# One transformer layer: attention and pooling mixer, routed experts, gated embedding

A Trainium2 kernel in Tile, and a series of changes to it. Each change is traced through the code, then its result is given.

The kernel takes 256 tokens of width 1024 through a mixing stage, top-two routing over 32 experts with gathered rows, and a gated embedding; a dense loop is defined for routing that exceeds the slots. Expert weights stream in pairs: load_pair pops region tags from queue, nc.sync loads them, and the tags go back to the tail of queue. For a pair, gate_up accumulates gate and up products of two experts in four 32-partition strips of one PSUM bank, hidden applies Silu, and down transposes the result and multiplies by the down weights. Every region tag holds one tile at a time, PSUM tags "acc" and "t" have two slots and "b" four, and a tile keeps its slot until its last reader is done. Dependencies between tiles order the engines, and the lists in todo place the group work between the matmuls of each pair.

## The inputs

The reference program's inputs, by name, type and shape:

~~~text
x: float32 [1, 256, 1024]
p: float32 [1, 1, 256, 256]
g_mix: float32 [1, 1024]
w_in: float32 [1, 1024, 2056]
b_f: float32 [1, 8]
w_pool: float32 [1, 4, 128, 128]
s_pool: float32 [1, 512]
w_out: float32 [1, 1024, 1024]
g_ffn: float32 [1, 1024]
w_grp: float32 [1, 1024, 4]
b_grp: float32 [1, 4]
w_rt: float32 [1, 1024, 32]
b_rt: float32 [1, 32]
w_e_gate: float32 [1, 4, 8, 1024, 512]
w_e_up: float32 [1, 4, 8, 1024, 512]
w_e_down: float32 [1, 4, 8, 512, 1024]
g_ple: float32 [1, 1024]
w_ple_gate: float32 [1, 1024, 1024]
w_ple_proj: float32 [1, 256, 1024]
g_final: float32 [1024]
~~~

## The kernel

This version passes the check below. Parts that the changes do not touch are left out, as marked.

~~~python
from contextlib import ExitStack
import concourse.bass as bass
import concourse.tile as tile
from concourse import mybir
from concourse.masks import make_identity
from concourse._compat import with_exitstack
F32 = mybir.dt.float32
F32R = mybir.dt.float32r
BF = mybir.dt.bfloat16
I32 = mybir.dt.int32
U32 = mybir.dt.uint32
AF = mybir.ActivationFunctionType
ALU = mybir.AluOpType
AX = mybir.AxisListType
PSUM = bass.MemoryType.PSUM
NEG = -1.0e30
EPS = 1e-6
WINDOWS = (2, 4, 8, 16)
RAW = -27.0 / 1024.0
@with_exitstack
def layer_kernel(ctx, tc, x, p, g_mix, w_in, b_f, w_pool, s_pool, w_out, g_ffn, w_grp, b_grp,
                 w_rt, b_rt, w_e_gate, w_e_up, w_e_down, g_ple, w_ple_gate, w_ple_proj, g_final, out):
    nc = tc.nc
    T, D = 256, 1024
    HD = 64
    NE, CAP, GCAP = 32, 32, 128
    NP, NQ = NE // 2, NE // 4
    const = ctx.enter_context(tc.tile_pool(name="const", bufs=1))
    big = ctx.enter_context(tc.tile_pool(name="big", bufs=1))
    wk = ctx.enter_context(tc.tile_pool(name="wk", bufs=1))
    st = ctx.enter_context(tc.tile_pool(name="st", bufs=1))
    psA = ctx.enter_context(tc.tile_pool(name="psA", bufs=2, space=PSUM))
    psB = ctx.enter_context(tc.tile_pool(name="psB", bufs=4, space=PSUM))
    def acc(name):
        return psA.tile([128, 512], F32, tag="acc", name=name)
    def tb_(name):
        return psA.tile([128, 512], F32, tag="t", name=name)
    def bankB(name):
        return psB.tile([128, 512], F32, tag="b", name=name)
    def region(i, name, dt=F32):
        return big.tile([128, 2048], dt, tag=f"R{i}", name=name)
    def halves(ids, name, rows):
        ts = [big.tile([128, 1024], F32, tag=f"R{i}", name=f"{name}{z}")
              .rearrange("p (k c) -> p k c", k=rows // 2) for z, i in enumerate(ids)]
        return ts, lambda r: ts[r // (rows // 2)][:, r % (rows // 2), :]
    def quarter(i, name, dt=F32):
        return big.tile([128, 1024], dt, tag=f"Q{i}", name=name)
    X = big.tile([128, 2, D], F32, tag="X", name="X")
    x_v = x[0].rearrange("(b p) d -> p b d", p=128)
    win_v = w_in[0].rearrange("(p k) c -> p k c", k=8)
    def by_cols(i, name, c0):
        ws = []
        for ch in range(2):
            w = region(i + ch, f"{name}{ch}").rearrange("p (k c) -> p k c", k=8)
            nc.sync.dma_start(w, win_v[:, :, c0 + 256 * ch:c0 + 256 * ch + 256])
            ws.append(w)
        return ws
    w_v = [t for kh in range(2) for t in halves((f"{8 + kh}a", f"{8 + kh}b"), f"w_v{kh}", 4)[0]]
    def load_v(k2):
        nc.sync.dma_start(w_v[k2], win_v[:, 2 * k2:2 * k2 + 2, 1536:2048])
    gm = const.tile([128, 8], F32, name="gm")
# ... lines 62 to 71 left out
    rows = const.tile([1, 44], F32, name="rows")
# ... lines 73 to 76 left out
    BD = region(7, "BD")
# ... lines 78 to 80 left out
    gf = const.tile([128, 8], F32, name="gf")
    nc.sync.dma_start(gf, g_ffn[0].rearrange("(p k) -> p k", k=8))
    gfn = const.tile([128, 2, 4], F32, name="gfn")
    nc.sync.dma_start(gfn, g_ffn[0].rearrange("(h p k) -> p h k", h=2, k=4))
    gp = const.tile([128, 4, 2], F32, name="gp")
    nc.sync.dma_start(gp, g_ple[0].rearrange("(q p k) -> p q k", q=4, k=2))
    wr = const.tile([128, 2, 4, 36], F32, tag="wr", name="wr")
# ... lines 88 to 96 left out
    ident = const.tile([128, 128], F32, name="ident")
    make_identity(nc, ident)
    ones = const.tile([128, 128], F32, name="ones")
    nc.gpsimd.memset(ones, 1.0)
    def rsqrt_steps(dst, sa, sb, name, raw=False):
        t = st.tile([128, 3], F32, tag="rs", bufs=3, name=name)
# ... lines 103 to 122 left out
    def run(*steps):
        steps = list(steps)
        while steps:
            steps = [g for g in steps if next(g, run) is not run]
    def rsqrt(*args):
        run(rsqrt_steps(*args))
    def sumsq(dst, src, name):
        junk = wk.tile([128, src.shape[1]], BF, tag="b", bufs=2, name=name)
        return nc.scalar.activation(junk, src, AF.Square, scale=D ** -0.5, accum_out=dst)
# ... lines 132 to 145 left out
    POOL_ORDER = (3, 2, 1, 0)
# ... lines 147 to 153 left out
    def split_upto(n):
        while nsplit[0] < min(n, len(pieces)):
            i = nsplit[0]
            nm, src = pieces[i]
            ready[nm] = split(region(2 + i % 3, "sp_" + nm, F32R), src, 2 if i == 0 else 1)
            nsplit[0] += 1
    ident_bf = const.tile([128, 128], BF, tag="bf0", name="ident_bf")
    nc.gpsimd.tensor_copy(ident_bf, ident)
    triu = const.tile([128, 128], F32, tag="triu", name="triu")
    nc.gpsimd.affine_select(triu, ones, pattern=[[1, 128]], compare_op=ALU.is_ge, fill=0.0,
                            base=0, channel_multiplier=-1)
    negm = const.tile([128, 128], BF, tag="bf1", name="negm")
# ... lines 166 to 169 left out
    rsel = const.tile([128, 4], F32, name="rsel")
    for s in range(4):
        nc.vector.tensor_reduce(rsel[:, s:s + 1], id4[:, :, s, :], axis=AX.XY, op=ALU.add)
    rone = const.tile([128, 1], F32, name="rone")
    nc.vector.tensor_add(rone, rsel[:, 1:2], rsel[:, 3:4])
    hsel = const.tile([128, 2, 4], F32, name="hsel")
    hone = const.tile([128, 2], F32, name="hone")
# ... lines 177 to 181 left out
    iou = const.tile([128, 32], U32, name="iou")
    nc.gpsimd.iota(iou, pattern=[[1, 32]], base=0, channel_multiplier=0)
    slot1 = const.tile([128, 32], F32, name="slot1")
    nc.gpsimd.iota(slot1, pattern=[[1, 32]], base=1, channel_multiplier=0,
                   allow_small_or_imprecise_dtypes=True)
    grev = const.tile([128, 4], F32, name="grev")
# ... lines 188 to 190 left out
    tok = const.tile([128, 2], F32, name="tok")
    nc.gpsimd.iota(tok, pattern=[[128, 2]], base=0, channel_multiplier=1,
                   allow_small_or_imprecise_dtypes=True)
    past = const.tile([128, 1], F32, name="past")
    nc.gpsimd.iota(past, pattern=[[0, 1]], base=2 * T, channel_multiplier=1,
                   allow_small_or_imprecise_dtypes=True)
    ramp = const.tile([128, 4, 16], F32, tag="ramp", name="ramp")
# ... lines 198 to 209 left out
    def x_transposes(tb, kh):
        pt = (tb_ if kh else acc)(f"at{tb}{kh}")
        for k4 in range(4):
            nc.tensor.transpose(pt[:, k4 * 128:(k4 + 1) * 128], X[:, tb, 4 * kh + k4::8], ident)
        return pt.rearrange("p (k t) -> p k t", k=4), wk.tile([128, 4, 128], F32, tag="a", bufs=3, name=f"a32{tb}{kh}")
    def x_gain(ats, tb, kh):
        pt, a32 = ats[tb, kh]
        nc.vector.tensor_tensor(a32, pt, gm[:, 4 * kh:4 * kh + 4, None].to_broadcast([128, 4, 128]), op=ALU.mult)
    def x_split(ats, tb, kh, eng=nc.vector):
        r = (slice(None), slice(4 * kh, 4 * kh + 4), slice(tb * 128, (tb + 1) * 128))
        nc.scalar.copy(aTh[r], ats[tb, kh][1])
        eng.tensor_tensor(aTl[r], ats[tb, kh][1], aTh[r].bitcast(F32), op=ALU.subtract)
    def mm3(o, l, r, first, last):
        for i, (a, b) in enumerate(((l[0], r[0]), (l[0], r[1]), (l[1], r[0]))):
            nc.tensor.matmul(o, lhsT=a, rhs=b, start=first and i == 0, stop=last and i == 2)
    ps_v = [bankB(f"ps_v{tb}") for tb in range(2)]
    def v_step(k2, tb):
        wh, wl = ready[f"v{k2}"]
        ts = slice(tb * 128, (tb + 1) * 128)
        for kk in range(2):
            k = 2 * k2 + kk
            mm3(ps_v[tb], (aTh[:, k, ts], aTl[:, k, ts]), (wh[:, kk, :], wl[:, kk, :]), k == 0, k == 7)
# ... lines 232 to 250 left out
    r1 = const.tile([128, 2], F32, name="r1")
    ss1 = st.tile([128, 2], F32, name="ss1")
# ... lines 253 to 265 left out
    V = big.tile([128, 1024], F32, tag="R5a", name="V").rearrange("p (b c) -> p b c", b=2)
    U = big.tile([128, 1024], F32, tag="R5b", name="U").rearrange("p (m t) -> p m t", m=4)
# ... lines 268 to 277 left out
    dg = wk.tile([128, 2, 128], F32, tag="k", bufs=3, name="dg")
    for tb in range(2):
        nc.vector.tensor_scalar(dg[:, tb, :], ident, r1[:, tb:tb + 1], None, op0=ALU.mult)
    fT = wk.tile([16, T], F32, tag="k", bufs=3, name="fT")
    nc.vector.tensor_copy(fT, psf[0:16, :T])
    bB = const.tile([128, 44], F32, name="bB")
    nc.vector.tensor_copy(bB, psb[:, :44])
    QK = region(6, "QK").rearrange("p (z m t) -> p z m t", z=2, m=4)
    qT, kT = QK[:, 0], QK[:, 1]
    def feature_block(nm, m):
        ps = bankB(f"ps_{nm}{m}")
        wh, wl = ready[f"{nm}{m}"]
# ... lines 290 to 293 left out
    def evacuate(ps, dst, m, scl=1.0):
        nc.vector.scalar_tensor_tensor(dst[:, m, :], ps[:, :T], scl, rB, op0=ALU.mult, op1=ALU.mult)
# ... lines 296 to 308 left out
    def pool_map(g):
        ps = bankB(f"ps_y{g}")
        nc.tensor.matmul(ps[:, :T], lhsT=wpl[:, g, :], rhs=U[:, g, :], start=True, stop=True)
        nc.scalar.activation(cTh[0][:, g, :], ps[:, :T], AF.Copy, scale=sp[:, g:g + 1])
        nc.vector.scalar_tensor_tensor(cTl[0][:, g, :], ps[:, :T], sp[:, g:g + 1],
                                       cTh[0][:, g, :].bitcast(F32), op0=ALU.mult, op1=ALU.subtract)
# ... lines 315 to 320 left out
    rB = wk.tile([128, T], F32, tag="k", bufs=3, name="rB")
    nc.vector.tensor_copy(rB, psr[:, :T])
    sp = const.tile([128, 4], F32, name="sp")
# ... lines 324 to 327 left out
    LF = wk.tile([128, 2, 4, 32], F32, tag="k", bufs=3, name="LF")
    nc.gpsimd.memset(LF, 0.0)
    warm = st.tile([1, 1], F32, name="warm")
# ... lines 331 to 335 left out
    fz = st.tile([128, 2, 8], F32, name="fz")
# ... lines 337 to 339 left out
    fe = st.tile([128, 2, 8], F32, name="fe")
    nc.vector.scalar_tensor_tensor(fe, fz, -1.0, fz, op0=ALU.mult, op1=ALU.min)
    fm = st.tile([128, 2, 8], F32, name="fm")
# ... lines 343 to 364 left out
    chi = wk.tile([128, T], F32R, tag="k", bufs=3, name="chi")
# ... lines 366 to 369 left out
    def bias_rows(name, tag, hi, lo, one):
        c = wk.tile([128, T], F32R, tag=tag, name=name)
        nc.vector.tensor_scalar(cpart, clo, lo, one, op0=ALU.mult, op1=ALU.add)
        nc.vector.scalar_tensor_tensor(c, chi, hi, cpart, op0=ALU.mult, op1=ALU.add)
        return c
# ... lines 375 to 382 left out
    def scores(hp):
        S = [acc(f"S{2 * hp + s}") for s in range(2)]
# ... lines 385 to 398 left out
        for s in range(2):
            nmx = st.tile([128, 2], F32, tag="nmx", bufs=4, name=f"nmx{2 * hp + s}")
# ... lines 401 to 403 left out
        for s in range(2):
            Pm = wk.tile([128, 384], F32, tag="a", bufs=3, name=f"P{2 * hp + s}")
            rsum = st.tile([128, 2], F32, tag="rsum", bufs=4, name=f"rsum{2 * hp + s}")
# ... lines 407 to 412 left out
        for s in range(2):
            Pm = Ps[s]
            rinv = st.tile([128, 2], F32, tag="rinv", bufs=4, name=f"rinv{2 * hp + s}")
# ... lines 416 to 419 left out
    def p_transposes(hp, Ps):
        pts = []
        for s in range(2):
# ... lines 423 to 425 left out
            PT = wk.tile([128, 384], F32, tag="b", bufs=2, name=f"PT{2 * hp + s}")
# ... lines 427 to 429 left out
    def values(hp, pts):
        if hp == 0:
            cTl.append(big.tile([128, 1024], F32R, tag="R5b", name="cTl1").rearrange("p (m t) -> p m t", m=4))
# ... lines 433 to 462 left out
    PT_ = p_transposes(0, Ps)
    for hp in range(1, 4):
# ... lines 465 to 467 left out
        PT_ = p_transposes(hp, Ps)
# ... lines 469 to 475 left out
    ones_bf = const.tile([128, 128], BF, tag="bf0", name="ones_bf")
    nc.gpsimd.tensor_copy(ones_bf, ones)
    triu_bf = const.tile([128, 128], BF, tag="bf1", name="triu_bf")
    nc.gpsimd.tensor_copy(triu_bf, triu)
    ss2 = st.tile([128, 2, 2], F32, name="ss2")
    r2 = const.tile([128, 2], F32, name="r2")
    L = st.tile([128, 2, 36], F32, name="L")
    gmx = st.tile([128, 2], F32, name="gmx")
    goh = st.tile([128, 2, 4], F32, name="goh")
    gfi = st.tile([128, 2], F32, name="gfi")
    ML = st.tile([128, 2, 32], F32, tag="ML", name="ML")
    tv = st.tile([128, 2, 8], F32, name="tv")
    ti = st.tile([128, 2, 8], U32, name="ti")
    oh = st.tile([128, 2, 2, 32], BF, name="oh")
    sel = st.tile([128, 2, 32], F32, name="sel")
    oq0 = wk.tile([128, 2, 128], F32, tag="c0", name="oq0")
    orr0 = wk.tile([128, 2, 128], F32, tag="c1", name="or0")
    selr = st.tile([128, 4], F32, name="selr")
    tTs, psls, pcss, g0 = {}, {}, {}, {}
    def chunk(tb, dh, k):
        return X[:, tb, dh * 512 + k:(dh + 1) * 512:4]
    def add_mixed(tb, dh, eng=nc.vector):
        xs = X[:, tb, dh * 512:(dh + 1) * 512]
        eng.tensor_tensor(xs, xs, po[2 * tb + dh], op=ALU.add)
    def square_half(tb, dh):
        sumsq(ss2[:, tb, dh:dh + 1], X[:, tb, dh * 512:(dh + 1) * 512], f"sq2{tb}{dh}")
    def half_transposes(tb, dh):
# ... lines 503 to 507 left out
        nc.scalar.copy(tTs[tb][:, dh], pt.rearrange("p (k t) -> p k t", k=4))
    def half_logits(tb, dh, ks=range(4)):
        if tb not in psls:
            psls[tb] = acc(f"ps_l{tb}")
        for k in ks:
            nc.tensor.matmul(psls[tb][:, 0:36], lhsT=tTs[tb][:, dh, k, :], rhs=wr[:, dh, k, :],
                             start=dh == 0 and k == 0, stop=dh == 1 and k == 3)
    def norm2(tb):
        return rsqrt_steps(r2[:, tb:tb + 1], ss2[:, tb, 0:1], ss2[:, tb, 1:2], f"r2{tb}")
# ... lines 517 to 528 left out
    def choose_experts(tb):
        nc.vector.max(tv[:, tb, :], ML[:, tb, :])
        nc.vector.max_index(ti[:, tb, :], tv[:, tb, :], ML[:, tb, :])
        nc.vector.tensor_tensor(oh[:, tb], ti[:, tb, 0:2, None].to_broadcast([128, 2, 32]),
                                iou[:, None, :].to_broadcast([128, 2, 32]), op=ALU.is_equal)
    def count(tb):
        pcs = pcss[tb] = acc(f"ps_cs{tb}")
        parts = [(triu_bf, tb)] + ([(ones_bf, 0)] if tb else [])
        for n, (l, b) in enumerate(parts):
            for j in range(2):
                nc.tensor.matmul(pcs[:, 0:32], lhsT=l, rhs=oh[:, b, j, :], start=n == 0 and j == 0,
                                 stop=n == len(parts) - 1 and j == 1)
    def first_slots(tb):
        e4 = lambda t: t.rearrange("p (e s) -> p e s", e=4)
        nc.vector.tensor_add(sel[:, tb, :], oh[:, tb, 0, :], oh[:, tb, 1, :])
        yield
        nc.vector.tensor_scalar(selr, sel[:, tb, 0:4], r2[:, tb:tb + 1], None, op0=ALU.mult)
        yield
        nc.vector.tensor_tensor(e4(oq0[:, tb, :]), pcss[tb][:, 0:4, None].to_broadcast([128, 4, 32]),
                                slot1[:, None, :].to_broadcast([128, 4, 32]), op=ALU.is_equal)
        yield
        nc.vector.tensor_tensor(e4(orr0[:, tb, :]), e4(oq0[:, tb, :]),
                                selr[:, :, None].to_broadcast([128, 4, 32]), op=ALU.mult)
    def all_places(tb):
        e8 = lambda t: t.rearrange("p (g e) -> p g e", g=4)
        nc.vector.tensor_tensor(aux[:, tb, :, 11:19], e8(pcss[tb][:, 0:32]), e8(sel[:, tb, :]), op=ALU.mult)
    def first_gather(tb, ks):
        for k in ks:
            if k not in g0:
                g0[k] = tb_(f"g0{k}") if k in (4, 5) else bankB(f"g0{k}")
            nc.tensor.matmul(g0[k][:, 0:128], lhsT=X[:, tb, k::8], rhs=orr0[:, tb, :],
                             start=tb == 0, stop=tb == 1)
    def first_gain(ks):
        for k in ks:
            if k % 2:
                nc.scalar.activation(xgs[0][:, k, :], g0[k][:, 0:128], AF.Copy, scale=gf[:, k:k + 1])
            else:
                nc.vector.tensor_scalar(xgs[0][:, k, :], g0[k][:, 0:128], gf[:, k:k + 1], None, op0=ALU.mult)
    def out_half(tb, dh, ms):
        for m in ms:
            out_proj(m, (tb,), (dh,))
# ... lines 570 to 596 left out
    aux = const.tile([128, 2, 4, 19], F32, tag="wr", name="aux")
    place1 = const.tile([128, 128], F32, tag="triu", name="place1")
    nc.gpsimd.iota(place1, pattern=[[1, 128]], base=1, channel_multiplier=0,
                   allow_small_or_imprecise_dtypes=True)
    run(norm2(1), first_slots(0))
    first_gather(0, range(4))
    choose_group(1)
    choose_experts(1)
    count(1)
    first_gather(0, (4, 5))
    run(first_slots(1))
    first_gather(1, range(4))
    xgs, sws = {}, {}
    xgs[0] = quarter(0, "xg0").rearrange("p (k s) -> p k s", k=8)
    first_gain(range(4))
    for tb in range(2):
        all_places(tb)
    ngm = st.tile([128, 2], F32, name="ngm")
    nc.gpsimd.tensor_scalar(ngm, gmx, -1.0, None, op0=ALU.mult)
    gex = st.tile([128, 2, 4], F32, name="gex")
    gsum = st.tile([128, 2], F32, name="gsum")
# ... lines 618 to 620 left out
    dv = st.tile([128, 2], F32, name="dv")
# ... lines 622 to 624 left out
    comb = const.tile([128, 2, 32], F32, tag="ramp", name="comb")
    ovi = st.tile([1, 1], I32, name="ovi")
    def combine_weights():
        gw = st.tile([128, 2], F32, name="gw")
        nc.vector.reciprocal(gw, gsum)
        w1 = st.tile([128, 2], F32, name="w1")
# ... lines 631 to 633 left out
        w2 = st.tile([128, 2], F32, name="w2")
        nc.vector.tensor_mul(w2, w1, dv)
        nc.vector.tensor_tensor(comb, oh[:, :, 0, :], w1[:, :, None].to_broadcast([128, 2, 32]), op=ALU.mult)
        comb2 = st.tile([128, 2, 32], F32, tag="ML", name="comb2")
        nc.vector.tensor_tensor(comb2, oh[:, :, 1, :], w2[:, :, None].to_broadcast([128, 2, 32]), op=ALU.mult)
        nc.vector.tensor_add(comb, comb, comb2)
    gsel = st.tile([128, 2, 4], BF, name="gsel")
    place = st.tile([128, 2, 4], F32, name="place")
    def token_places():
# ... lines 643 to 654 left out
        cmx = st.tile([128, 2], F32, name="cmx")
# ... lines 656 to 658 left out
        most = st.tile([128, 1], F32, name="most")
        nc.vector.scalar_tensor_tensor(most, cmx[:, 1:2], CAP / GCAP, cmx[:, 0:1], op0=ALU.mult, op1=ALU.max)
        fit = st.tile([128, 1], F32, name="fit")
        nc.vector.tensor_scalar(fit, most, float(CAP), None, op0=ALU.is_le)
        nc.vector.tensor_scalar(ovi, most[0:1, :], float(CAP), None, op0=ALU.is_gt)
        nc.vector.tensor_scalar(aux[:, :, :, 0], tok[:, :, None].to_broadcast([128, 2, 4]), fit, None, op0=ALU.mult)
        nc.vector.tensor_scalar(aux[:, :, :, 1], ones[:, 0:8].rearrange("p (b g) -> p b g", b=2), fit, None,
                                op0=ALU.mult)
        nc.vector.tensor_copy(aux[:, :, :, 2], r2[:, :, None].to_broadcast([128, 2, 4]))
        for tb in range(2):
            nc.vector.tensor_scalar(aux[:, tb, :, 3:11], comb[:, tb, :].rearrange("p (g e) -> p g e", g=4), fit, None,
                                    op0=ALU.mult)
    wg_v = w_e_gate[0].rearrange("g e (p k) f -> (g e) p k f", k=8)
    wu_v = w_e_up[0].rearrange("g e (p k) f -> (g e) p k f", k=8)
    wd_v = w_e_down[0].rearrange("g e (f p c) d -> (g e) p f c d", f=2, c=2)
    queue = [("8a", "8b"), ("9a", "9b"), 10, 11, 12, 13, 14, 15, 0, 1, 7, 16, 17, 6, 18, 19, 2, 3, 4, ("5a", "5b")]
    def stream(name, src):
        i = queue.pop(0)
        rows = src.shape[1]
        if isinstance(i, tuple):
            ts, row = halves(i, name, rows)
            for z, t in enumerate(ts):
                nc.sync.dma_start(t, src[:, z * rows // 2:(z + 1) * rows // 2, :])
            return i, row
        w = region(i, name).rearrange("p (k c) -> p k c", k=rows)
        nc.sync.dma_start(w, src)
        return i, lambda r: w[:, r, :]
    def two_halves(i, name):
        return [big.tile([128, 1024], F32, tag=f"R{z}", name=f"{name}{n}") for n, z in enumerate(i)]
    def split_region():
        return queue.pop(next(n for n, i in enumerate(queue) if isinstance(i, tuple)))
    first = [None, None]
    def load_first(z):
        t = quarter(3 - z, f"w_first{z}").rearrange("p (k f) -> p k f", k=2)
        nc.sync.dma_start(t, wg_v[0, :, 2 * z:2 * z + 2, :])
        first[z] = t
    def load_last():
        gu, dn, used = {}, {}, []
        for j in range(2):
            e = NE - 2 + j
# ... lines 699 to 702 left out
            for h in range(2):
                if j:
                    w = region(queue.pop(0), f"wd{e}{h}").rearrange("p (f c d) -> p f c d", f=2, c=2)
                    for f in range(2):
                        nc.sync.dma_start(w[:, f], wd_v[e, :, f, :, 512 * h:512 * h + 512])
                    dn[j, h] = lambda c, w=w: w[:, c // 2, c % 2, :]
                else:
                    dn[j, h] = stream(f"wd{e}{h}", wd_v[e, :, h])[1]
        queue.extend(used)
        return gu, dn
    def load_pair(pi):
        if pi == NE // 2 - 1:
            return load_last()
        es = (2 * pi, 2 * pi + 1)
        gu, dn, used = {}, {}, []
        for kh in range(2):
            for nm, v in (("g", wg_v), ("u", wu_v)):
                for j, e in enumerate(es):
                    if (nm, e, kh) == ("g", 0, 0):
                        load_first(0)
                        gu[nm, j, kh] = lambda r: first[r // 2][:, r % 2, :]
                        continue
                    i, gu[nm, j, kh] = stream(f"w{nm}{e}{kh}", v[e, :, 4 * kh:4 * kh + 4, :])
                    used.append(i)
                    if (nm, e, kh) == ("u", 3, 0):
                        load_first(1)
        for ch in range(2):
            for j, e in enumerate(es):
                if (e, ch) == (3, 0):
                    extra = quarter(1, "wd_extra")
                    nc.sync.dma_start(extra, wd_v[e, :, 0, 0, :])
                    i = queue.pop(0)
                    rest = big.tile([128, 1024], F32, tag=f"R{i[0]}", name="wd_rest")
                    nc.sync.dma_start(rest, wd_v[e, :, 0, 1, :])
                    dn[j, ch] = lambda r: rest if r else extra
                else:
                    i, dn[j, ch] = stream(f"wd{e}{ch}", wd_v[e, :, ch])
                used.append(i)
        if pi == 0:
            used[0:2] = [("8a", "9a"), ("8b", "9b")]
        queue.extend(used)
        return gu, dn
    Xc, auxc, rowi, smalls, ocs = {}, {}, {}, {}, {}
    def small(g):
        if g not in smalls:
            smalls[g] = st.tile([128, 9], F32, name=f"small{g}")
        return smalls[g]
    def in_group(g):
        pg_ = wk.tile([128, 2, 128], F32, tag="c0", name=f"ing{g}")
        for tb in range(2):
            nc.vector.tensor_scalar(pg_[:, tb, :], place1, place[:, tb, g:g + 1], None, op0=ALU.is_equal)
        return pg_
    def compact(g):
        pg_ = in_group(g)
        pa = tb_(f"aux{g}p")
        for tb in range(2):
            nc.tensor.matmul(pa[:, 0:19], lhsT=pg_[:, tb, :], rhs=aux[:, tb, g, :], start=tb == 0, stop=tb == 1)
        auxc[g] = st.tile([128, 19], F32, tag="auxc", bufs=2, name=f"auxc{g}")
        nc.vector.tensor_copy(auxc[g], pa[:, 0:19])
        Xc[g] = xrows[g % 2]
        for dh in range(2):
            px = tb_(f"xc{g}{dh}")
            ds = slice(dh * 512, (dh + 1) * 512)
            for tb in range(2):
                nc.tensor.matmul(px, lhsT=pg_[:, tb, :], rhs=X[:, tb, ds], start=tb == 0, stop=tb == 1)
            nc.scalar.copy(Xc[g][:, ds], px)
    def row_numbers(g):
        rowi[g] = st.tile([128, 1], I32, name=f"rowi{g}")
        free = small(g)[:, 0:1]
        nc.vector.tensor_scalar(free, auxc[g][:, 1:2], -1.0, 1.0, op0=ALU.mult, op1=ALU.add)
        nc.vector.scalar_tensor_tensor(rowi[g], free, past, auxc[g][:, 0:1], op0=ALU.mult, op1=ALU.add)
    def one_hots(q):
        a, e = auxc[q // 2], 11 + 4 * (q % 2)
        oo = wk.tile([128, 2, 128], F32, tag="c1", name=f"oq{q}")
        nc.vector.tensor_tensor(oo[:, 0, :].rearrange("p (e s) -> p e s", e=4),
                                a[:, e:e + 4, None].to_broadcast([128, 4, 32]),
                                slot1[:, None, :].to_broadcast([128, 4, 32]), op=ALU.is_equal)
        nc.vector.tensor_scalar(oo[:, 1, :], oo[:, 0, :], a[:, 2:3], None, op0=ALU.mult)
        return oo[:, 0, :], oo[:, 1, :]
    def gather(q, kh, orr, bank=tb_):
        if q not in xgs:
            xgs[q] = quarter((0, 2)[q % 2], f"xg{q}").rearrange("p (k s) -> p k s", k=8)
        pg = bank(f"pgx{q}{kh}")
        for k4 in range(4):
            nc.tensor.matmul(pg[:, k4 * 128:(k4 + 1) * 128], lhsT=Xc[q // 2][:, 4 * kh + k4::8], rhs=orr,
                             start=True, stop=True)
        nc.vector.tensor_tensor(xgs[q][:, 4 * kh:4 * kh + 4, :], pg.rearrange("p (k t) -> p k t", k=4),
                                gf[:, 4 * kh:4 * kh + 4, None].to_broadcast([128, 4, 128]), op=ALU.mult)
    def spread_weights(q, oq):
        oc = ocs[q] = wk.tile([128, 128], F32, tag="c2", name=f"oc{q}")
        e = 3 + 4 * (q % 2)
        nc.vector.tensor_tensor(oc.rearrange("p (e s) -> p e s", e=4), oq.rearrange("p (e s) -> p e s", e=4),
                                auxc[q // 2][:, e:e + 4, None].to_broadcast([128, 4, 32]), op=ALU.mult)
    def scatter_weights(q):
        pw = tb_(f"sw{q}p")
        nc.tensor.transpose(pw[:, 0:128], ocs[q], ident)
        sws[q] = wk.tile([128, 128], F32, tag="k", bufs=3, name=f"sw{q}")
        nc.scalar.copy(sws[q], pw[:, 0:128])
    pair_w = load_pair(0)
    def gate_up(pi, kh, gu, pg):
        xg = xgs[pi // 2]
        for k in range(4 * kh, 4 * kh + 4):
            for c in range(4):
                j = c % 2
                sl = 64 * (pi % 2) + 32 * j
                nc.tensor.matmul(pg[32 * c:32 * c + 32, :], lhsT=xg[:, k, sl:sl + 32],
                                 rhs=gu["gu"[c // 2], j, kh](k % 4), start=k == 0, stop=k == 7,
                                 tile_position=(0, 32 * c))
    def hidden(pi, pg):
        act = wk.tile([128, 512], F32, tag="a", bufs=3, name=f"act{pi}")
        nc.scalar.activation(act[64:128, :], pg[0:64, :], AF.Silu)
        nc.vector.tensor_mul(act[64:128, :], act[64:128, :], pg[64:128, :])
        return act
    def hidden_transposes(pi, act):
# ... lines 817 to 821 left out
        at = wk.tile([128, 4, 64], F32, tag="b", bufs=2, name=f"at{pi}")
        nc.vector.tensor_copy(at, pa[:, :256].rearrange("p (c s) -> p c s", c=4))
        return at
    def down(pi, act, dn, between=None):
        at = hidden_transposes(pi, act)
        if between:
            between()
        pd = acc(f"pd{pi}")
        for c in range(4):
            for gI in range(4):
                j, dh = gI % 2, gI // 2
                nc.tensor.matmul(pd[32 * gI:32 * gI + 32, :], lhsT=at[:, c, 32 * j:32 * j + 32],
                                 rhs=dn[j, c // 2](c % 2)[:, dh * 512:(dh + 1) * 512],
                                 start=c == 0, stop=c == 3, tile_position=(0, 32 * gI))
        return pd
    def stack(pi, pd, ys):
        rs = slice(64 * (pi % 2), 64 * (pi % 2) + 64)
        nc.scalar.copy(ys[rs, 0:512], pd[0:64, :])
        nc.vector.tensor_copy(ys[rs, 512:1024], pd[64:128, :])
# ... lines 841 to 848 left out
    def load_embedding():
        p_in = wk.tile([128, 2, 256], F32, tag="b", bufs=2, name="p_in")
        nc.sync.dma_start(p_in, p[0, 0].rearrange("(b p) e -> p b e", p=128))
        i, wpp = stream("wpp", w_ple_proj[0].rearrange("(p k) c -> p k c", k=2))
        queue.append(i)
        return p_in, wpp
    def embedding(p_in, wpp):
# ... lines 856 to 860 left out
        pT = wk.tile([128, 2, T], F32, tag="a", bufs=3, name="pT")
# ... lines 862 to 868 left out
    def load_gate():
        v = w_ple_gate[0].rearrange("(q p k) c -> q p k c", q=4, k=2)
        return [stream(f"wpg{i}", v[i])[1] for i in range(4)]
    pws = [pair_w, load_pair(1)]
    p0, p1 = queue[0:8], queue[8:20]
    queue[0:20] = p1[0:4] + p0[0:4] + p1[4:8] + p0[4:8] + p1[8:12]
    pgs0 = [acc(f"pg{pi}") for pi in range(2)]
    gate_up(0, 0, pws[0][0], pgs0[0])
    gate_up(1, 0, pws[1][0], pgs0[1])
    first_gather(1, (4, 5))
    for k in (6, 7):
        for tb in range(2):
            first_gather(tb, (k,))
    first_gain(range(4, 8))
    gate_up(0, 1, pws[0][0], pgs0[0])
    act0 = hidden(0, pgs0[0])
    combine_weights()
    token_places()
    gate_up(1, 1, pws[1][0], pgs0[1])
    pair_w = load_pair(2)
    yss = {0: quarter(3, "ys0")}
    pd = down(0, act0, pws[0][1])
    act1 = hidden(1, pgs0[1])
    stack(0, pd, yss[0])
    pd = down(1, act1, pws[1][1])
    xrows = two_halves(split_region(), "xrows")
    compact(0)
    oq, orr = one_hots(0)
    spread_weights(0, oq)
    scatter_weights(0)
    oq, orr = one_hots(1)
    spread_weights(1, oq)
    stack(1, pd, yss[0])
    for kh in range(2):
        gather(1, kh, orr)
    scatter_weights(1)
    gpm = gp.rearrange("p q k -> p (q k)")
    nc.gpsimd.tensor_scalar(gpm, gpm, 0.5 * RAW, None, op0=ALU.mult)
    hTs, PPc, Z, r3, ings = {}, {}, {}, {}, {}
    LG = 3
    def chunk2(m):
        q, k = m // 2, m % 2
        return slice(256 * q + k, 256 * (q + 1), 2)
    def last_gain():
# ... lines 913 to 916 left out
        for dh in range(2):
            nc.scalar.activation(gfB[:, dh * 512:(dh + 1) * 512], pgs_[dh], AF.Copy, scale=RAW)
    def add_rows(g):
        for dh in range(2):
            xs = Xc[g][:, dh * 512:(dh + 1) * 512]
            nc.vector.tensor_add(xs, xs, Ys[g][dh])
    def half_norm(g):
        half_squares(g)
        half_root(g)
    def half_squares(g, dhs=range(2)):
        for dh in dhs:
            sumsq(small(g)[:, 1 + dh:2 + dh], Xc[g][:, dh * 512:(dh + 1) * 512], f"sq3{g}{dh}")
    def half_root(g):
        s = small(g)[:, 1:3]
        r3[g] = small(g)[:, 3:4]
        rsqrt(r3[g], s[:, 0:1], s[:, 1:2], f"r3s{g}", True)
    def fin_tile(g):
        if g < LG:
            return two_halves(r_ht, f"fin{g}")
        t = big.tile([128, 2048], F32, tag="X", name=f"fin{g}")
        return [t[:, 0:1024], t[:, 1024:2048]]
    fins = {}
    def turn(g, mh):
        hT = fins[g][0].rearrange("p (m t) -> p m t", m=8)
        pt = tb_(f"ht{g}{mh}")
        for m4 in range(4):
            nc.tensor.transpose(pt[:, m4 * 128:(m4 + 1) * 128], Xc[g][:, chunk2(4 * mh + m4)], ident)
        nc.vector.tensor_tensor(hT[:, 4 * mh:4 * mh + 4, :], pt.rearrange("p (m t) -> p m t", m=4),
                                gpm[:, 4 * mh:4 * mh + 4, None].to_broadcast([128, 4, 128]), op=ALU.mult)
        hTs[g] = hT
    def z_direct(g, ms):
        if g not in Z:
            Z[g] = [bankB(f"Z{g}{i}") for i in range(2)]
        for m in ms:
            for i in range(2):
                nc.tensor.matmul(Z[g][i], lhsT=hTs[g][:, m, :], rhs=wpg[m // 2](m % 2)[:, 512 * i:512 * i + 512],
                                 start=m == 0, stop=m == 7)
    def z_keep():
        for i in range(2):
            nc.scalar.copy(fins[LG][0][:, 512 * i:512 * i + 512], Z[LG][i])
    def z_again():
        Z[LG] = [bankB(f"Ze{i}") for i in range(4)]
        for i in range(4):
            nc.tensor.matmul(Z[LG][i][:, 0:256], lhsT=ident, rhs=fins[LG][0][:, 256 * i:256 * i + 256], start=True,
                             stop=False)
    def embedding_rows(g, dh):
        if dh == 0:
            ings[g] = in_group(g)
            PPc[g] = fins[g][1]
        ds = slice(dh * 512, (dh + 1) * 512)
        pp = tb_(f"ppc{g}{dh}")
        for tb in range(2):
            nc.tensor.matmul(pp, lhsT=ings[g][:, tb, :], rhs=PP[tb][:, ds], start=tb == 0, stop=tb == 1)
        nc.scalar.activation(PPc[g][:, ds], pp, AF.Copy, scale=0.5)
    def gates(g):
        c = 1024 // len(Z[g])
        for i, z in enumerate(Z[g]):
            nc.scalar.activation(fins[g][0][:, c * i:c * i + c], z[:, 0:c], AF.Tanh, scale=r3[g])
# ... lines 975 to 992 left out
    def dense_path():
        tD = [t.rearrange("p (k t) -> p k t", k=4) for t in two_halves(r_ht, "tD")]
        for tb in range(2):
            for kh in range(2):
                pt = tb_(f"td{tb}{kh}")
                for k4 in range(4):
                    nc.tensor.transpose(pt[:, k4 * 128:(k4 + 1) * 128], X[:, tb, 4 * kh + k4::8], ident)
                nc.vector.tensor_copy(tD[kh][:, :, tb * 128:(tb + 1) * 128],
                                      pt.rearrange("p (k t) -> p k t", k=4))
        dgd = wk.tile([128, 2, 128], F32, tag="c0", name="dgd")
# ... lines 1003 to 1006 left out
        rbd = wk.tile([128, T], F32, tag="c1", name="rbd")
        nc.vector.tensor_copy(rbd, prd[:, :T])
        for k in range(8):
            t = tD[k // 4][:, k % 4, :]
            nc.vector.scalar_tensor_tensor(t, t, gf[:, k:k + 1], rbd,
                                           op0=ALU.mult, op1=ALU.mult)
        wdd_v = w_e_down[0].rearrange("g e (c p) d -> (g e) p c d", p=128)
        wgu_v = [v[0].rearrange("g e (p k) f -> (g e) p k f", k=8) for v in (w_e_gate, w_e_up)]
        with tc.For_i(0, NE, 1) as e:
            aD = [wk.tile([128, 2, T], F32, tag="b", bufs=2, name=f"aD{z}") for z in range(2)]
            for c in range(4):
                ph = [acc(f"ph{c}{j}") for j in range(2)]
                for j in range(2):
                    wgu = quarter(1 + j, f"wgu{c}{j}").rearrange("p (k f) -> p k f", k=8)
                    nc.gpsimd.dma_start(wgu, wgu_v[j][bass.ds(e, 1), :, :, c * 128:(c + 1) * 128]
                                      .rearrange("o p k f -> p (o k) f"))
                    for k in range(8):
                        nc.tensor.matmul(ph[j][:, :T], lhsT=wgu[:, k, :], rhs=tD[k // 4][:, k % 4, :],
                                         start=k == 0, stop=k == 7)
                a = aD[c // 2][:, c % 2, :]
                nc.scalar.activation(a, ph[0][:, :T], AF.Silu)
                nc.vector.tensor_mul(a, a, ph[1][:, :T])
            cc = st.tile([128, 2], F32, tag="cc", name="cc")
            nc.vector.tensor_copy(cc, comb[:, :, bass.ds(e, 1)].rearrange("p b o -> p (b o)"))
            for dh in range(2):
                pdd = [tb_(f"pdd{dh}{tb}") for tb in range(2)]
                for c in range(4):
                    wdc = wk.tile([128, 512], F32, tag="a", bufs=3, name=f"wdc{dh}{c}")
# ... lines 1035 to 1051 left out
        sD = st.tile([128, 2, 4], F32, name="sD")
        for tb in range(2):
            for dh in range(2):
                sumsq(sD[:, tb, dh:dh + 1], X[:, tb, dh * 512:(dh + 1) * 512], f"sqd{tb}{dh}")
            rD = st.tile([128, 2], F32, name=f"rD{tb}")
            rsqrt(rD[:, 0:1], sD[:, tb, 0:1], sD[:, tb, 1:2], f"rd3{tb}", True)
            for dh in range(2):
                ds = slice(dh * 512, (dh + 1) * 512)
                xs = X[:, tb, ds]
                zD = acc(f"zd{tb}{dh}")
                for m in range(8):
                    nc.tensor.matmul(zD, lhsT=hD[m // 4][:, m % 4, tb * 128:(tb + 1) * 128], rhs=wpg[m // 2](m % 2)[:, ds],
                                     start=m == 0, stop=m == 7)
                sg = wk.tile([128, 512], F32, tag="a", bufs=3, name=f"sgd{tb}{dh}")
                nc.scalar.activation(sg, zD, AF.Tanh, scale=rD[:, 0:1])
                nc.vector.scalar_tensor_tensor(sg, sg, 1.0, PP[tb][:, ds], op0=ALU.add, op1=ALU.mult)
                nc.vector.scalar_tensor_tensor(xs, sg, 0.5, xs, op0=ALU.mult, op1=ALU.add)
# ... lines 1069 to 1072 left out
                nc.vector.scalar_tensor_tensor(X[:, tb, ds], X[:, tb, ds], rD[:, 1:2], gfB[:, ds], op0=ALU.mult,
                                               op1=ALU.mult)
        nc.gpsimd.dma_start(out[0].rearrange("(b p) d -> p b d", p=128), X)
    def new_quad(q):
        oqs[q] = one_hots(q)
        spread_weights(q, oqs[q][0])
    oqs = {}
    yTs, zls, ysl, zsl = {}, {}, {}, {}
    def half_of(pi):
        return slice(64 * (pi % 2), 64 * (pi % 2) + 64)
    def gained(pi):
        yTs[pi] = wk.tile([128, 8, 64], F32, tag="a", bufs=3, name=f"yT{pi}")
# ... lines 1085 to 1088 left out
        nc.vector.tensor_tensor(yTs[pi], pt.rearrange("p (m s) -> p m s", m=8),
                                gpm[:, :, None].to_broadcast([128, 8, 64]), op=ALU.mult)
    def z_rows(pi, ms=range(8)):
        if ms[0] == 0:
            zls[pi] = acc(f"zl{pi}")
        for m in ms:
            for dh in range(2):
                nc.tensor.matmul(zls[pi][64 * dh:64 * dh + 64, :], lhsT=yTs[pi][:, m, :],
                                 rhs=wpg[m // 2](m % 2)[:, dh * 512:(dh + 1) * 512],
                                 start=m == 0, stop=m == 7, tile_position=(0, 64 * dh))
        if ms[-1] == 7:
            if pi == NP - 4:
                zs[pi // 2] = quarter(0, "zs6")
            stack(pi, zls[pi], zs[pi // 2])
    def z_scatter(q, gs, n=128):
        for g in gs:
            nc.tensor.matmul(Z[LG][g][:, 0:256], lhsT=sws[q][0:n, :], rhs=zs[q][0:n, 256 * g:256 * g + 256],
                             start=False, stop=False)
    zs = {}
    sw1 = last_o = oq1 = None
    def last_slots():
        nonlocal oq1
        oq1 = wk.tile([128, 128], F32, tag="c0", name="oq1")
        nc.vector.tensor_tensor(oq1.rearrange("p (g s) -> p g s", g=4),
                                auxc[LG][:, 18:19, None].to_broadcast([128, 4, 32]),
                                slot1[:, None, :].to_broadcast([128, 4, 32]), op=ALU.is_equal)
        nc.vector.tensor_scalar(oq1, oq1, auxc[LG][:, 10:11], None, op0=ALU.mult)
    def last_weights():
        nonlocal sw1
        ps = tb_("sw1p")
        nc.tensor.transpose(ps[:, 0:128], oq1, ident)
        sw1 = wk.tile([128, 128], F32, tag="c1", name="sw1")
        nc.scalar.copy(sw1, ps[:, 0:128])
    def last_rows_home():
        nonlocal last_o
        zs[NQ - 1], last_o = two_halves(r_ht, "last")
    def new_fin(g):
        fins[g] = fin_tile(g)
    def scatter_q(q):
        scatter(q, yss[q])
    todo = {pi: [[], [], [], []] for pi in range(2, NP - 1)}
    def plan(pi, *places):
        for have, new in zip(todo[pi], places):
            have.extend(new)
    def zs_of(g, *ms):
        return [lambda m=m: z_direct(g, (m,)) for m in ms]
    def quad_rows(q):
        return ([lambda: scatter_weights(q), lambda: gather(q, 0, oqs[q][1])],
                [lambda: gather(q, 1, oqs[q][1], acc)])
    def zr(pi, *ms):
        return [lambda: z_rows(pi, ms)]
    def emb_of(g):
        return [lambda dh=dh: embedding_rows(g, dh) for dh in range(2)]
    for g in range(LG + 1):
        rows = quad_rows(2 * g + 1)
        if g:
            plan(4 * g, [lambda g=g: scatter_q(2 * g - 1), lambda g=g: new_quad(2 * g + 1), lambda g=g: add_rows(g - 1)],
                 *rows)
        if g < LG:
            plan(4 * g + 2, [lambda g=g: scatter_q(2 * g), lambda g=g: row_numbers(g)])
            plan(4 * g + 3, [lambda: compact(1), lambda: new_quad(2)] if g == 0 else
                 [lambda g=g: compact(g + 1), lambda g=g: new_quad(2 * g + 2)] if g == 1 else [lambda: new_quad(6)],
                 *quad_rows(2 * g + 2))
        e, at = g - 1, 4 * g
        if g:
            plan(at, [], [], [lambda e=e: e < LG - 1 and new_fin(e), lambda e=e: turn(e, 0), lambda e=e: turn(e, 1)],
                 [lambda e=e: half_norm(e)])
            end = [lambda e=e: gates(e), lambda e=e: finish(e, fins[e][1])]
        if g == 1:
            plan(at + 1, zs_of(e, 0, 1, 2), zs_of(e, 3), zs_of(e, 4), zs_of(e, 5, 6, 7))
            plan(at + 2, [], emb_of(e)[:1], emb_of(e)[1:], end)
        elif g == 2:
            plan(at, [], [], [], zs_of(e, 0, 1, 2))
            plan(at + 1, zs_of(e, 3, 4), zs_of(e, 5), zs_of(e, 6), zs_of(e, 7) + emb_of(e) + end)
        elif g == 3:
            plan(at, [], [], [], zs_of(e, 0, 1, 2, 3))
            plan(at + 1, zs_of(e, 4, 5), zs_of(e, 6), zs_of(e, 7), end[:1])
            plan(at + 2, end[1:])
    plan(2, [], [], [], [lambda: embedding(*emb)])
    plan(4, [], [], [], [last_gain])
    plan(10, [lambda: compact(LG), lambda: new_fin(LG), lambda: row_numbers(LG)],
         [lambda: turn(LG, 0), lambda: turn(LG, 1)], zs_of(LG, 0), zs_of(LG, 1, 2, 3) + [lambda: new_fin(LG - 1)] +
         emb_of(LG - 1))
    plan(11, zs_of(LG, 4, 5), [], [], zs_of(LG, 6, 7) + [z_keep] + emb_of(LG))
    plan(12, [], [], [], [lambda: gained(12)])
    plan(13, zr(12, 0, 1), zr(12, 2), [], zr(12, 3, 4, 5, 6, 7) + [last_slots, lambda: scatter_q(NQ - 2), last_weights,
# ... lines 1175 to 1178 left out
    def fill(pi, n):
        for f in todo[pi][n]:
            f()
    for pi in range(2, NP - 1):
        gu, dn = pair_w
        if pi == 2:
            PP = two_halves(split_region(), "PP")
# ... lines 1186 to 1214 left out
    def rows_of(j):
        return slice(half_of(pi).start + 32 * j, half_of(pi).start + 32 * j + 32)
# ... lines 1217 to 1224 left out
    def hidden1(j):
        a = acts[j] = wk.tile([128, 256], F32, tag="a", bufs=3, name=f"act{pi}{j}")
        nc.scalar.activation(a[64:128, :], pgs[j][0:64, 0:256], AF.Silu)
        nc.vector.tensor_mul(a[64:128, :], a[64:128, :], pgs[j][64:128, 0:256])
    def hidden_transposes1(j):
# ... lines 1230 to 1233 left out
        ats1[j] = wk.tile([128, 2, 64], F32, tag="b", bufs=2, name=f"at{pi}{j}")
# ... lines 1235 to 1250 left out
    def y_last(dh):
        ds = slice(dh * 512, (dh + 1) * 512)
        pys = tb_(f"yl{dh}")
        nc.tensor.matmul(pys, lhsT=sws[Q], rhs=ys[:, ds], start=True, stop=True)
        nc.vector.tensor_add(Xc[LG][:, ds], Xc[LG][:, ds], pys)
    def gained1(j, dh):
        if pi not in yTs:
            yTs[pi] = wk.tile([128, 8, 64], F32, tag="a", bufs=3, name=f"yT{pi}")
# ... lines 1259 to 1318 left out
_INS = ['x', 'p', 'g_mix', 'w_in', 'b_f', 'w_pool', 's_pool', 'w_out', 'g_ffn', 'w_grp', 'b_grp',
        'w_rt', 'b_rt', 'w_e_gate', 'w_e_up', 'w_e_down', 'g_ple', 'w_ple_gate', 'w_ple_proj', 'g_final']
_OUTS = [((1, 256, 1024), 'float32')]
def kernel(**inputs):
# ... lines 1323 to 1329 left out
    for name in _INS:
        a = _np.ascontiguousarray(inputs[name])
        arrays[f"in_{name}_dram"] = a
        args.append(nc.dram_tensor(f"in_{name}_dram", a.shape, _mybir.dt.from_np(a.dtype), kind="ExternalInput").ap())
    for i, (shape, dtype) in enumerate(_OUTS):
        dt = _mybir.dt.from_np(_np.dtype(dtype))
        args.append(nc.dram_tensor(f"out_{i}_dram", shape, dt, kind="ExternalOutput").ap())
# ... lines 1337 to 1341 left out
~~~

## The check

Each version is built for the chip and then run in the instruction-level simulator with its race detector on. The run must end, and the outputs must be finite and agree with the reference within bounds. A version can fail by a data race (a PSUM bank conflict among them), a semaphore race, a deadlock, NaN or inf, wrong values, a read of memory that it has not written, or a refusal by the build. The simulator fills memory that was never written with NaN and refuses most reads of bytes that still belong to an earlier tile. Tile gives a tile its slot at its first write; tiles of one tag take their slots in the order in which the code first writes them, while other ready work may be reordered; a deadlock over slots is found when the kernel is built.

## Change 1, to the kernel above

~~~diff
--- before.py
+++ after.py
@@ -560,7 +560,7 @@
                              start=tb == 0, stop=tb == 1)
     def first_gain(ks):
         for k in ks:
-            if k % 2:
+            if k % 2 and k != 3:
                 nc.scalar.activation(xgs[0][:, k, :], g0[k][:, 0:128], AF.Copy, scale=gf[:, k:k + 1])
             else:
                 nc.vector.tensor_scalar(xgs[0][:, k, :], g0[k][:, 0:128], gf[:, k:k + 1], None, op0=ALU.mult)
@@ -605,10 +605,12 @@
     count(1)
     first_gather(0, (4, 5))
     run(first_slots(1))
-    first_gather(1, range(4))
     xgs, sws = {}, {}
     xgs[0] = quarter(0, "xg0").rearrange("p (k s) -> p k s", k=8)
-    first_gain(range(4))
+    first_gather(1, range(2))
+    first_gain(range(2))
+    first_gather(1, (2,))
+    first_gain((2,))
     for tb in range(2):
         all_places(tb)
     ngm = st.tile([128, 2], F32, name="ngm")
@@ -671,7 +673,7 @@
     wg_v = w_e_gate[0].rearrange("g e (p k) f -> (g e) p k f", k=8)
     wu_v = w_e_up[0].rearrange("g e (p k) f -> (g e) p k f", k=8)
     wd_v = w_e_down[0].rearrange("g e (f p c) d -> (g e) p f c d", f=2, c=2)
-    queue = [("8a", "8b"), ("9a", "9b"), 10, 11, 12, 13, 14, 15, 0, 1, 7, 16, 17, 6, 18, 19, 2, 3, 4, ("5a", "5b")]
+    queue = [("8a", "8b"), ("9a", "9b"), 10, 11, 12, 13, 14, 15, 0, 1, 7, 16, 17, 6, 18, 19, 2, 3, 4]
     def stream(name, src):
         i = queue.pop(0)
         rows = src.shape[1]
@@ -729,12 +731,11 @@
         for ch in range(2):
             for j, e in enumerate(es):
                 if (e, ch) == (3, 0):
-                    extra = quarter(1, "wd_extra")
-                    nc.sync.dma_start(extra, wd_v[e, :, 0, 0, :])
-                    i = queue.pop(0)
-                    rest = big.tile([128, 1024], F32, tag=f"R{i[0]}", name="wd_rest")
-                    nc.sync.dma_start(rest, wd_v[e, :, 0, 1, :])
-                    dn[j, ch] = lambda r: rest if r else extra
+                    i = ("5a", "5b")
+                    rows_ = [big.tile([128, 1024], F32, tag="R5b", name="wd_row0"), quarter(1, "wd_row1")]
+                    for c in range(2):
+                        nc.sync.dma_start(rows_[c], wd_v[e, :, 0, c, :])
+                    dn[j, ch] = lambda r: rows_[r]
                 else:
                     i, dn[j, ch] = stream(f"wd{e}{ch}", wd_v[e, :, ch])
                 used.append(i)
@@ -799,9 +800,9 @@
         sws[q] = wk.tile([128, 128], F32, tag="k", bufs=3, name=f"sw{q}")
         nc.scalar.copy(sws[q], pw[:, 0:128])
     pair_w = load_pair(0)
-    def gate_up(pi, kh, gu, pg):
+    def gate_up(pi, kh, gu, pg, ks=range(4)):
         xg = xgs[pi // 2]
-        for k in range(4 * kh, 4 * kh + 4):
+        for k in (4 * kh + k4 for k4 in ks):
             for c in range(4):
                 j = c % 2
                 sl = 64 * (pi % 2) + 32 * j
@@ -870,10 +871,13 @@
         v = w_ple_gate[0].rearrange("(q p k) c -> q p k c", q=4, k=2)
         return [stream(f"wpg{i}", v[i])[1] for i in range(4)]
     pws = [pair_w, load_pair(1)]
-    p0, p1 = queue[0:8], queue[8:20]
-    queue[0:20] = p1[0:4] + p0[0:4] + p1[4:8] + p0[4:8] + p1[8:12]
+    p0, p1 = queue[0:9], queue[9:20]
+    queue[0:20] = p0[0:1] + p1[0:3] + p0[1:5] + p1[3:7] + p0[5:9] + p1[7:11]
     pgs0 = [acc(f"pg{pi}") for pi in range(2)]
-    gate_up(0, 0, pws[0][0], pgs0[0])
+    gate_up(0, 0, pws[0][0], pgs0[0], range(2))
+    first_gather(1, (3,))
+    first_gain((3,))
+    gate_up(0, 0, pws[0][0], pgs0[0], (2, 3))
     gate_up(1, 0, pws[1][0], pgs0[1])
     first_gather(1, (4, 5))
     for k in (6, 7):
~~~

The change splits the k=2 and k=3 parts of the first gather and gain, the latter into gate_up(0, 0), drops ("5a","5b") from the initial queue, puts wd_row0 in R5b and wd_row1 in Q1, and re-slices queue. Two things are to be checked: whether xgs[0][:, 3, :] is written before gate_up reads it, and whether the re-sliced queue lists every free region exactly once.

`gate_up(0, 0, pws[0][0], pgs0[0], range(2))` reads k = 0 and 1, which `first_gain(range(2))` wrote earlier. Then `first_gather(1, (3,))` adds the tb = 1 product to `g0[3]`, `first_gain((3,))` takes the `nc.vector.tensor_scalar` branch, and the call with `(2, 3)` follows. Each k gets one tb = 0 and one tb = 1 matmul. `g0[3]` stays open in its own 2 KiB bank while gate_up starts sums in `pgs0[0]`; the Trainium skill, "PSUM — Partial Sum Buffer", says a start clears bits only in its own bank. The partial sum survives, and row 3 is written before it is read.

`load_pair(0)` pops 11 of 19 entries and appends 11. `load_pair(1)` pops 16, 17, 6, 18, 19, 2, 3, 4, `("8a", "9a")`, `("8b", "9b")` and 10, and appends these with `("5a", "5b")`. Queue is 8 + 12 = 20 entries, none repeated. The slices reassemble 1 + 3 + 4 + 4 + 4 + 4 = 20 entries without overlap, so each region stands once; xrows draws `("8a", "9a")` and PP `("5a", "5b")`. The twelve regions that `load_pair(2)` pops are freed by gate_up calls of pairs 0 and 1 and, for 15, by `down(0, ...)`; wd20 and wd_row0 are freed by `down(1, ...)`. None of these calls needs a tile of `load_pair(2)`, of xrows or of PP.

Verdict: it passes the check.

Result: the version passed the check.

## Change 2, to the kernel above

~~~diff
--- before.py
+++ after.py
@@ -722,19 +722,25 @@
                         load_first(0)
                         gu[nm, j, kh] = lambda r: first[r // 2][:, r % 2, :]
                         continue
+                    if (nm, e, kh) == ("u", 3, 0):
+                        two = big.tile([128, 1024], F32, tag="R5a", name="wu_two").rearrange("p (k f) -> p k f", k=2)
+                        nc.sync.dma_start(two, v[e, :, 0:2, :])
+                        ones_ = [wk.tile([128, 512], F32, tag="a", bufs=3, name=f"wu_one{r}") for r in range(2)]
+                        for r in range(2):
+                            nc.sync.dma_start(ones_[r], v[e, :, 2 + r, :])
+                        gu[nm, j, kh] = lambda r: two[:, r, :] if r < 2 else ones_[r - 2]
+                        load_first(1)
+                        continue
                     i, gu[nm, j, kh] = stream(f"w{nm}{e}{kh}", v[e, :, 4 * kh:4 * kh + 4, :])
                     used.append(i)
-                    if (nm, e, kh) == ("u", 3, 0):
-                        load_first(1)
         for ch in range(2):
             for j, e in enumerate(es):
                 if (e, ch) == (3, 0):
-                    extra = quarter(1, "wd_extra")
-                    nc.sync.dma_start(extra, wd_v[e, :, 0, 0, :])
-                    i = queue.pop(0)
-                    rest = big.tile([128, 1024], F32, tag=f"R{i[0]}", name="wd_rest")
-                    nc.sync.dma_start(rest, wd_v[e, :, 0, 1, :])
-                    dn[j, ch] = lambda r: rest if r else extra
+                    i = ("5a", "5b")
+                    rows_ = [big.tile([128, 1024], F32, tag="R5b", name="wd_row0"), quarter(1, "wd_row1")]
+                    for c in range(2):
+                        nc.sync.dma_start(rows_[c], wd_v[e, :, 0, c, :])
+                    dn[j, ch] = lambda r: rows_[r]
                 else:
                     i, dn[j, ch] = stream(f"wd{e}{ch}", wd_v[e, :, ch])
                 used.append(i)
~~~

The change loads expert 3's first up-weight half into R5a and two "a" tiles, and its first down half into R5b and Q1, leaving the initial queue as it was. Two things are to be checked: whether split_region gives xrows and PP different regions, and whether successive tiles of R5a and R5b in load_pair(1) are released before the next ones are needed.

In `load_pair(1)` the special up half pops nothing, so 16, 17, 6, 18, 19, 2, 3, 4 serve the streams up to wd20. Then `i = ("5a", "5b")` is appended without a pop, and wd21 pops the real `("5a", "5b")` and appends it too. Queue has 21 entries with that pair twice. `load_pair(2)` pops neither copy, so `split_region` hands one to xrows and the other to PP.

On R5a wu_two is read by `gate_up(1, 0, ...)`, then wd21's first half by `down(1, ...)`; on R5b wd_row0 is read at c = 0 and wd21's second half at c = 3. Earlier readers need no later tile, so this place holds.

The shared pair does not. `compact(0)` writes `xrows[0]` into the only R5a slot, and `Xc[g] = xrows[g % 2]` keeps that tile alive for `compact(2)` in trip 7. PP0 waits for R5a. `embedding_rows(0, 0)` in trip 6 reads PP0 in the first write of its "t" tile. The "t" tiles of `compact(2)` come later in that tag's order, so xrows0 is never released: a deadlock.

Verdict: it deadlocks.

Result: the version deadlocked.

~~~text
DeadlockException: Deadlock detected!
Tile PP0_1649 (needed by I-1764, InstTensorCopy from kernel.py::874) is waiting for a slot of tag 'R5a' of pool 'big' (bufs=1); all of that tag's slots are held by xrows0_1583.
Tile pp2_1769 (needed by I-1770, InstMatmult from kernel.py::872) is waiting for a slot of tag 't' of pool 'psA' (bufs=2); all of that tag's slots are held by pp0_1761, pp1_1765.
Tile wu81_1789 (needed by I-1790, InstDMACopy from kernel.py::684) is waiting for a slot of tag 'R13' of pool 'big' (bufs=1); all of that tag's slots are held by wpp_1653.
Tile wu91_1791 (needed by I-1792, InstDMACopy from kernel.py::684) is waiting for a slot of tag 'R14' of pool 'big' (bufs=1); all of that tag's slots are held by wg60_1655.
[cut]
~~~

## Change 3, on top of change 1

~~~diff
--- before.py
+++ after.py
@@ -724,10 +724,17 @@
                         load_first(0)
                         gu[nm, j, kh] = lambda r: first[r // 2][:, r % 2, :]
                         continue
+                    if (nm, e, kh) == ("u", 3, 0):
+                        two = big.tile([128, 1024], F32, tag="R5a", name="wu_two").rearrange("p (k f) -> p k f", k=2)
+                        nc.sync.dma_start(two, v[e, :, 0:2, :])
+                        ones_ = [wk.tile([128, 512], F32, tag="a", bufs=3, name=f"wu_one{r}") for r in range(2)]
+                        for r in range(2):
+                            nc.sync.dma_start(ones_[r], v[e, :, 2 + r, :])
+                        gu[nm, j, kh] = lambda r: two[:, r, :] if r < 2 else ones_[r - 2]
+                        load_first(1)
+                        continue
                     i, gu[nm, j, kh] = stream(f"w{nm}{e}{kh}", v[e, :, 4 * kh:4 * kh + 4, :])
                     used.append(i)
-                    if (nm, e, kh) == ("u", 3, 0):
-                        load_first(1)
         for ch in range(2):
             for j, e in enumerate(es):
                 if (e, ch) == (3, 0):
~~~

The change loads expert 3's first up-weight half into wu_two on R5a and two wu_one tiles of tag "a", so load_pair(1) takes one region fewer from queue. Two things are to be checked: whether the three "a" slots serve both wu_one tiles and act0 without a circular wait, and whether queue[0:9] and queue[9:20] still cover every region once.

Tag "a" has `bufs=3`. `load_pair(1)` fills two slots with the wu_one tiles, and `hidden(0, pgs0[0])` takes the third for act0. The wu_one tiles are read in `gate_up(1, 0, pws[1][0], pgs0[1])` at k = 2 and 3, c = 3. Those matmuls need `xgs[0]`, weights and `pgs0[1]`, nothing from an act tile. act1 is the fourth "a" tile: it takes a slot that gate_up frees, while act0 is read by `down(0, ...)`. Every wait points to earlier work, so no circle forms.

`load_pair(1)` starts from 19 entries. It pops 16, 17, 6, 18, 19, 2, 3, 4, `("8a", "9a")` and `("8b", "9b")`, which is 10, and appends these with `("5a", "5b")`, which is 11. Nine remain: 10 to 15, 0, 1, 7. So p0 is exactly the remaining nine and p1 the eleven appended, and 1 + 3 + 4 + 4 + 4 + 4 = 20 lists each once. The twelve that `load_pair(2)` pops, 10, 16, 17, 6, 11 to 14, 18, 19, 2 and 3, are freed by gate_up calls of pairs 0 and 1. xrows takes `("5a", "5b")`, whose wu_two and wd_row0 are read by the end of `down(1, ...)`; PP takes `("8a", "9a")`.

Verdict: it passes the check.

Result: the version passed the check.

## Change 4, to the kernel above

~~~diff
--- before.py
+++ after.py
@@ -722,10 +722,17 @@
                         load_first(0)
                         gu[nm, j, kh] = lambda r: first[r // 2][:, r % 2, :]
                         continue
+                    if (nm, e, kh) == ("u", 3, 0):
+                        two = big.tile([128, 1024], F32, tag="R5a", name="wu_two").rearrange("p (k f) -> p k f", k=2)
+                        nc.sync.dma_start(two, v[e, :, 0:2, :])
+                        ones_ = [wk.tile([128, 512], F32, tag="a", bufs=3, name=f"wu_one{r}") for r in range(2)]
+                        for r in range(2):
+                            nc.sync.dma_start(ones_[r], v[e, :, 2 + r, :])
+                        gu[nm, j, kh] = lambda r: two[:, r, :] if r < 2 else ones_[r - 2]
+                        load_first(1)
+                        continue
                     i, gu[nm, j, kh] = stream(f"w{nm}{e}{kh}", v[e, :, 4 * kh:4 * kh + 4, :])
                     used.append(i)
-                    if (nm, e, kh) == ("u", 3, 0):
-                        load_first(1)
         for ch in range(2):
             for j, e in enumerate(es):
                 if (e, ch) == (3, 0):
~~~

The change loads expert 3's first up-weight half into wu_two on R5a and two wu_one tiles of tag "a" in place of a queue region. Two things are to be checked: whether wu_two's reads in gate_up can finish without waiting on wd_rest if both use R5a, and whether the unchanged queue[0:8] and queue[8:20] slices leave an order that load_pair(2) can follow.

wu_two is the first tile that `load_pair(1)` puts on R5a. With one pop fewer, wd20 lands on 4 and `i = queue.pop(0)` returns `("5a", "5b")`, so wd_rest is the second tile on R5a. wu_two is read by `gate_up(1, 0, ...)` at k = 0 and 1. That call needs `xgs[0]`, `pgs0[1]` and kh = 0 weights, all of whose loads stand before wd_rest in the code. wd_rest is read only by `down(1, ...)` at c = 1. The wait runs one way: gate_up ends, R5a frees, wd_rest loads. The two wu_one tiles and act0 fill the three "a" slots, and gate_up needs no act tile.

Nine entries remain and 11 are appended, 20 in all without a repeat. p0 is 10 to 15, 0, 1; p1 begins with 7, so wg40 goes to R7. Its tenant wd11 is read by `down(0, ...)`, which uses act0 and weights of `load_pair(0)`, nothing of `load_pair(2)`. The other eleven regions are freed by gate_up calls of pairs 0 and 1. xrows takes `("5a", "5b")` and PP `("8a", "9a")`.

Verdict: it passes the check.

Result: the version passed the check.

## Change 5, to the kernel above

~~~diff
--- before.py
+++ after.py
@@ -729,12 +729,11 @@
         for ch in range(2):
             for j, e in enumerate(es):
                 if (e, ch) == (3, 0):
-                    extra = quarter(1, "wd_extra")
-                    nc.sync.dma_start(extra, wd_v[e, :, 0, 0, :])
-                    i = queue.pop(0)
-                    rest = big.tile([128, 1024], F32, tag=f"R{i[0]}", name="wd_rest")
-                    nc.sync.dma_start(rest, wd_v[e, :, 0, 1, :])
-                    dn[j, ch] = lambda r: rest if r else extra
+                    i = ("5a", "5b")
+                    rows_ = [big.tile([128, 1024], F32, tag="R5b", name="wd_row0"), quarter(1, "wd_row1")]
+                    for c in range(2):
+                        nc.sync.dma_start(rows_[c], wd_v[e, :, 0, c, :])
+                    dn[j, ch] = lambda r: rows_[r]
                 else:
                     i, dn[j, ch] = stream(f"wd{e}{ch}", wd_v[e, :, ch])
                 used.append(i)
~~~

The change loads expert 3's first down-weight half into wd_row0 on R5b and wd_row1 on Q1, appending ("5a","5b") to used without popping a region. Two things are to be checked: whether wd_row0 can get R5b before down(1) needs it, given the tile that stream puts there, and whether xrows and PP receive different regions from split_region.

When `load_pair(1)` reaches the down weights, the head of queue is `("5a", "5b")`, and wd20 pops it. `halves` places row 0 of wd20 on R5a and row 1, tile wd201, on R5b. The next item, (3, 0), also puts wd_row0 on R5b, a tag with one slot. Both belong to `down(1, ...)`. At c = 0, gI = 1 reads `dn[1, 0](0)`, which is wd_row0; at c = 1, gI = 0 and 2 read `dn[0, 0](1)`, which is wd201. All these matmuls write the one bank of `pd`, where accesses to a tile keep code order.

The circle is closed: the DMA into wd_row0 waits for R5b; wd201 holds R5b until the c = 1 matmuls; those stand behind the c = 0 matmul; and that one waits for wd_row0.

At the second place `("5a", "5b")` was popped once and appended twice, so `split_region` gives xrows and PP the same pair. That fault comes later: xrows0 needs R5a, which wd20's row 0 keeps until `down(1, ...)` has read it, and down(1) is already stuck.

Verdict: it deadlocks.

Result: the version deadlocked.

~~~text
DeadlockException: Deadlock detected!
Tile wd_row0_1370 (needed by I-1372, InstDMACopy from kernel.py::735) is waiting for a slot of tag 'R5b' of pool 'big' (bufs=1); all of that tag's slots are held by wd201_1367.
Tile gfB_1909 (needed by I-2049, InstDMACopy from kernel.py::912) is waiting for a slot of tag 'Q3' of pool 'big' (bufs=1); all of that tag's slots are held by ys0_1525.
Tile wg610_1659 (needed by I-1661, InstDMACopy from kernel.py::681) is waiting for a slot of tag 'R8a' of pool 'big' (bufs=1); all of that tag's slots are held by wd210_1374.
Tile wg611_1660 (needed by I-1662, InstDMACopy from kernel.py::681) is waiting for a slot of tag 'R9a' of pool 'big' (bufs=1); all of that tag's slots are held by wd211_1375.
[cut]
~~~
